# A change to a kernel

A Trainium2 kernel in raw Bass. Each change is traced through the code before it is run; then its result is given, and at the end why.

## The inputs

From the reference program:

~~~python
D_MODEL = 1024
BATCH = 1
SEQ = 256
DEPTH = 2
CTX_LEN = 256
GRID_W = 64
HEAD_DIM = 64
ROPE_THETA = 10000.0
EPS = 1e-6
NEG_INF = -1e30
D_FF = 2816
N_BRANCH = 4
BRANCH_W = 256
WA_Q_HEADS = 4
WA_KV_HEADS = 2
WA_WINDOW = 128
WA_BLOCK = 128
NA_HEADS = 4
NA_ROWS = 8
NA_COLS = 16
NA_QCOLS = 16
NA_KCOLS = 32
GA_Q_HEADS = 4
GA_KV_HEADS = 2
GA_BLOCK = 128
SSM_HEADS = 4
SSM_HEAD_DIM = 64
SSM_GROUPS = 2
SSM_STATE = 128
SSM_CONV = 5
SSM_CHUNK = 128
SSM_INNER = SSM_HEADS * SSM_HEAD_DIM
SSM_CONV_CH = SSM_INNER + 2 * SSM_GROUPS * SSM_STATE
IN_SIZES = (WA_Q_HEADS * HEAD_DIM, WA_KV_HEADS * HEAD_DIM, WA_KV_HEADS * HEAD_DIM,
            NA_HEADS * HEAD_DIM, NA_HEADS * HEAD_DIM, NA_HEADS * HEAD_DIM,
            GA_Q_HEADS * HEAD_DIM, GA_KV_HEADS * HEAD_DIM, GA_KV_HEADS * HEAD_DIM,
            SSM_INNER, SSM_CONV_CH, 2 * SSM_HEADS,
            N_BRANCH * D_MODEL)
kernel_name = 'hybrid_flow_backbone'
~~~

The reference program's inputs, by name, type and shape:

~~~text
x: float32 [1, 256, 1024]
c: float32 [1, 1024]
ctx: float32 [1, 256, 1024]
c_ctx: float32 [1024]
w_mod: float32 [2, 1024, 9216]
b_mod: float32 [2, 9216]
norm_ffn1: float32 [2, 1024]
ffn1_w_gate: float32 [2, 1024, 2816]
ffn1_w_up: float32 [2, 1024, 2816]
ffn1_w_down: float32 [2, 2816, 1024]
norm_mix: float32 [2, 1024]
w_in: float32 [2, 1024, 6920]
b_gate: float32 [2, 4096]
attn_sink: float32 [2, 4]
na_rpb: float32 [2, 4, 15, 31]
qk_norm_q: float32 [2, 64]
qk_norm_k: float32 [2, 64]
ssm_conv_w: float32 [2, 5, 768]
ssm_conv_b: float32 [2, 768]
ssm_dt_bias: float32 [2, 2, 4]
ssm_a_log: float32 [2, 2, 4]
ssm_d: float32 [2, 4]
ssm_norm: float32 [2, 256]
w_branch: float32 [2, 4, 256, 1024]
w_out: float32 [2, 1024, 1024]
norm_ffn2: float32 [2, 1024]
ffn2_w_gate: float32 [2, 1024, 2816]
ffn2_w_up: float32 [2, 1024, 2816]
ffn2_w_down: float32 [2, 2816, 1024]
final_norm: float32 [1024]
~~~

## The kernel

This version passes the check below. Parts that the changes do not touch are left out, as marked.

~~~python
from contextlib import ExitStack
import math
import numpy as np
import concourse.bass as bass
from concourse import mybir
F32 = mybir.dt.float32
F32R = mybir.dt.float32r
ALU = mybir.AluOpType
ACT = mybir.ActivationFunctionType
AX_X = mybir.AxisListType.X
P = 128
LAYERS = 2
D = 1024
DC = D // P
LAT, CTX = 256, 256
TOK = LAT + CTX
# ... lines 17 to 21 left out
SCALE = HD ** -0.5
# ... lines 23 to 28 left out
AQ, AK, AV, BQ, BK, BV, CQ, CK, CV, Z, XS, SB_, SC_ = 0, 2, 3, 4, 6, 8, 10, 12, 13, 14, 16, 18, 20
# ... lines 30 to 96 left out
class Signal:
# ... lines 98 to 100 left out
    def done(self, ins, step=None):
        ins.then_inc(self.sem, self.by)
        self.count += self.by
        self.values[self.name, step] = self.count
    def mark(self, step):
        self.values[self.name, step] = self.count
    def wait(self, eng, step):
        eng.wait_ge(self.sem, self.values.get((self.name, step), self.by))
# ... lines 109 to 128 left out
HALVED = [(0, (1, 2)), (0, "out"), (0, (2, 2)), (1, (1, 2))]
# ... lines 130 to 133 left out
def plan_units():
    units, first = [], {}
    def stage(name, n, kind, rows, dmas=1):
        first[name] = len(units)
        units.extend(Unit(kind, rows, dmas) for _ in range(n))
# ... lines 139 to 160 left out
        unit.product = products
        products += unit.kind == "product"
    return units, first
def build(nc, values, x, c, ctx_tokens, c_ctx, w_mod, b_mod, norm_ffn1, ffn1_w_gate, ffn1_w_up, ffn1_w_down,
# ... lines 165 to 167 left out
    units, first = plan_units()
    product_units = [u for u, unit in enumerate(units) if unit.kind == "product"]
    ffn_weights = {1: (ffn1_w_gate, ffn1_w_up, ffn1_w_down), 2: (ffn2_w_gate, ffn2_w_up, ffn2_w_down)}
    with ExitStack() as ctx:
        def sb(name, shape, dt=F32, where=ctx):
            return where.enter_context(nc.sbuf_tensor(name, shape, dt))
        def signal(name, by=1):
            return Signal(nc, ctx, name, values, by)
        X = sb("X", [P, DC, TOK])
        h_hi = sb("h_hi", [P, DC, TOK], F32R)
        h_lo = sb("h_lo", [P, DC, TOK], F32R)
# ... lines 179 to 195 left out
        early_root = sb("early_root", [P, 8])
# ... lines 197 to 201 left out
        eps_col = sb("eps_col", [P, 1])
# ... lines 203 to 220 left out
        with ExitStack() as region:
            Q = sb("Q", [P, 8, TOK], F32, region)
# ... lines 223 to 246 left out
        unit_done = ctx.enter_context(nc.semaphore("unit_done"))
# ... lines 248 to 280 left out
        h_hi_made = signal("h_hi_made")
        h_made = signal("h_made")
        act_chain = signal("act_chain")
        dve_chain = signal("dve_chain")
        pool_chain = signal("pool_chain")
# ... lines 286 to 298 left out
        mixed = signal("mixed")
        y_stored = signal("y_stored")
# ... lines 301 to 305 left out
        gates_stored = [signal(f"gates_stored{i}", 16) for i in range(2)]
        gates_loaded = [signal(f"gates_loaded{i}", 16) for i in range(2)]
# ... lines 308 to 313 stand in the diff
        ssm_done = signal("ssm_done")
        ssm_read = signal("ssm_read")
        y_hi_made = signal("y_hi_made")
# ... lines 317 to 332 left out
        def attention_tasks(last_layer):
            return [(br, i, st, qt) for br in range(3) for i in range(2) for st in range(1 if last_layer else 2) for qt in range(2)]
        SOURCES = (2, 3, 0, 1)
        def source_turn(last_layer, step):
            return (0, 1, 2, 3, 5, 6, 7, 8)[step] if last_layer else 2 * step
        def source_at(last_layer, t):
            for step in range(8):
                if source_turn(last_layer, step) == t:
                    return step, step // 4, SOURCES[step % 4]
            return None
# ... lines 343 to 348 stand in the diff
        def gate_slot(d, k):
            if d % 2 == 0:
                return nbias[:, k, :, :].rearrange("p t c -> p (t c)")
            return probs[:, k, :]
        def last_gate(j):
            return (wa[:, 0, :], wa[:, 1, :], gstage[:, 0, :], gstage[:, 1, :])[j % 4]
# ... lines 355 to 360 stand in the diff
            return (h // 2 * HD, P + h * HD, 3 * P + h // 2 * HD)[br]
        def dve_link(dve, ins):
            dve_chain.done(ins, dve_chain.count)
            dve.wait_ge(dve_chain.sem, dve_chain.count)
        def act_link(act, ins):
            act_chain.done(ins, act_chain.count)
            act.wait_ge(act_chain.sem, act_chain.count)
        block = ctx.enter_context(nc.Block())
        def tokens(l, name):
            return LAT if l == LAYERS - 1 and name in ("q", "merge", "ffn2") else TOK
        def in_tokens(l, c):
            return tokens(l, "q") if c in QCHUNKS or c >= SC_ else TOK
        def streams(n):
            return range(n // LAT)
# ... lines 375 to 391 left out
        def next_norm(l, name):
            if name == (1, 2):
                return (l, "mix"), TOK
            if name == "out":
                return (l, 2), tokens(l, "ffn2")
# ... lines 397 to 408 left out
        def stream_cols(st):
            return slice(st * LAT, (st + 1) * LAT)
# ... lines 411 to 427 left out
        def _(sp):
# ... lines 429 to 433 left out
            def load(u, i, per, *sources):
                unit = units[u]
                if u >= SLOTS or not isinstance(i, int):
                    old = units[u - SLOTS + per[0]]
                    if old.kind == "mod":
                        sp.wait_ge(unit_done, u - SLOTS + 1 + i * per[0])
# ... lines 440 to 455 left out
            for l in range(LAYERS):
                if l == 0:
                    for j in range(MOD_FIRST):
                        unit = units[first["mod"] + j]
                        if j >= SLOTS:
                            sp.wait_ge(unit_done, j - SLOTS + 1)
# ... lines 462 to 494 left out
        def split_hi(act, n, i=0, per=(0, 0)):
# ... lines 496 to 502 left out
            act.activation(w_hi[n % 2][:, 0:unit.rows, :], raw[unit.slot][:, 0:unit.rows, :], ACT.Copy).then_inc(hi_made, 1)
        def split_lo(dve, n, i=0, per=(0, 0)):
            if n >= len(product_units):
                return
            unit = units[product_units[n]]
            dve.wait_ge(hi_made, n + 1 + i * per[1])
            if n >= 2:
                dve.wait_ge(unit_done, product_units[n - 2] + 1 + i * per[0])
            dve.tensor_tensor(w_lo[n % 2][:, 0:unit.rows, :], raw[unit.slot][:, 0:unit.rows, :],
                              w_hi[n % 2][:, 0:unit.rows, :].bitcast(F32), ALU.subtract).then_inc(lo_made, 1)
# ... lines 513 to 522 left out
        def _(pe):
            def product(u, i, per, *terms):
                unit = units[u]
# ... lines 526 to 539 left out
                mm.then_inc(unit_done, 1)
            def hi_pass(u, psum, n):
                unit = units[u]
                s = unit.product % 2
                pe.wait_ge(hi_made, unit.product + 1)
                for k in range(DC):
                    pe.matmul(psum, w_hi[s][:, k, :], h_hi[:, k, 0:n], start=(k == 0), stop=False)
                    mm = pe.matmul(psum, w_hi[s][:, k, :], h_lo[:, k, 0:n], start=False, stop=False)
                mm.then_inc(hi_used, 1)
            def lo_pass(u, psum, n):
                unit = units[u]
                s = unit.product % 2
                pe.wait_ge(lo_made, unit.product + 1)
# ... lines 553 to 558 stand in the diff
                s = unit.product % 2
# ... lines 560 to 566 stand in the diff
                        if d == 0:
                            y_made.wait(pe, (l, 2 * k + c))
                        row = w_hi[s][:, 2 * k + c, :]
# ... lines 570 to 577 left out
                mm.then_inc(unit_done, 1)
            def first_pair(a, b, n, key, between=None):
                pe.wait_ge(lo_made, units[a[0]].product + 1 + a[1] * a[2][1])
                for st in streams(n):
                    cols = stream_cols(st)
                    last = st == streams(n)[-1]
                    behind = 2 if last else 4
                    for step in range(DC + behind):
                        if (st, step) == (0, 4) and key != (0, 1) and n > LAT:
                            sum_squares(key, 1)
                        for which, ((u, _, _), k) in enumerate(((a, step), (b, step - behind))):
                            if not 0 <= k < DC:
                                continue
                            if which == 0:
                                h_made.wait(pe, (*key, k, st))
                            s = units[u].product % 2
                            psum, hi, lo = bank[which][:, cols], h_hi[:, k, cols], h_lo[:, k, cols]
# ... lines 595 to 598 left out
                            if (which, st, k) == (1, 0, 0):
                                pe.wait_ge(lo_made, units[b[0]].product + 1 + b[1] * b[2][1])
                            mm = pe.matmul(psum, w_lo[s][:, k, :], hi, start=False, stop=(k == DC - 1))
                            if k == DC - 1 and last:
                                mm.then_inc(unit_done, 1)
                                if which == 0 and between:
                                    between()
            def h_rhs(n):
                return lambda k: (h_hi[:, k, 0:n], h_lo[:, k, 0:n])
            def sum_squares(key, st):
                cols = stream_cols(st)
                (summed if key == (0, 1) else pooled).wait(pe, (key, DC - 2, st))
                pe.matmul(sum_bank(key, st)[:, cols], const("ones"), wb[:, 1, cols], start=True, stop=False)
# ... lines 612 to 614 left out
            def modulation(i, j):
# ... lines 616 to 623 left out
                mm.then_inc(unit_done, 1)
# ... lines 625 to 630 left out
            def sum_macs(u):
                for g in sum_after.get(u, ()):
# ... lines 633 to 635 left out
                    elif l == 0 and chunk0 == 3 * DC:
                        vectors.wait(pe, (0, "gate"))
# ... lines 638 to 669 left out
            def down(l, ffn, part, n):
# ... lines 671 to 673 left out
                for d in range(sweep_steps(l, (ffn, part))):
                    if a0 + d >= 2:
                        pe.wait_ge(added, a0 + d - 1)
                    cols = stream_cols(d // DC) if (l, (ffn, part)) in HALVED else slice(0, n)
# ... lines 678 to 753 left out
            for l in range(LAYERS):
                last_layer = l == LAYERS - 1
# ... lines 756 to 793 left out
                n_tasks = len(tasks)
# ... lines 795 to 820 left out
                def mix(job):
                    br, i, st, _ = tasks[2 * job]
                    if job >= 1:
                        y_stored.wait(pe, (l, job - 1))
# ... lines 825 to 852 left out
                last_source = source_turn(last_layer, 7)
                for t in range(mixer_turns(last_layer)):
                    if 1 <= t <= n_tasks:
                        turn(t - 1)
                    if t < n_tasks:
                        score(t)
                    for j, idx in enumerate(gates_at(last_layer, t)):
# ... lines 860 to 862 left out
                        if j == 0:
                            if t >= 2 and t % 2 == 0 and t // 2 <= n_tasks // 2:
                                mix(t // 2 - 1)
                            found = source_at(last_layer, t - 1)
                            if found:
                                state_output(*found)
                            found = source_at(last_layer, t)
# ... lines 870 to 877 left out
                for d in range(DC):
                    if d + AHEAD < DC:
                        j = d + AHEAD
                        gate_open.wait(pe, (l, STORED + j - 1))
                        hi_pass(first["gate", l, j], bank[6][:, 0:n], n)
                        lo_pass(first["gate", l, j], bank[6][:, 0:n], n)
# ... lines 884 to 886 left out
                u0, a0 = first["out", l], add_first[l, "out"]
                for d in range(sweep_steps(l, "out")):
# ... lines 889 to 897 stand in the diff
                    up(l, 2, part, n)
                    down(l, 2, part, n)
# ... lines 900 to 907 left out
        def _(act):
            def square(key, k, st):
                if k >= 2:
                    pooled.wait(act, (key, max(k - 2, 1), st))
                squares.done(act.activation(wa[:, k % 2, stream_cols(st)], X[:, k, stream_cols(st)], ACT.Square), (key, k, st))
# ... lines 913 to 917 left out
            def root(key, psum_signal, step, psum, dst, scale):
                psum_signal.wait(act, step)
                roots.done(act.activation(dst, psum, ACT.Sqrt, bias=eps_col[0:psum.shape[0], 0:1], scale=scale), key)
            def norm_root(key, st):
                root((key, st), sums, (key, st), sum_bank(key, st)[:, stream_cols(st)], rstd[:, stream_cols(st)], 1.0 / D)
                if key[0] != "final" and key != (0, 1):
                    vectors.wait(act, (key[0], "rest" if key[1] == 2 or key == (0, "mix") else "in"))
            def norm_hi(key, k, st):
                normed.wait(act, (*key, k, st))
                h_hi_made.done(act.activation(h_hi[:, k, stream_cols(st)], wa[:, k % 2, stream_cols(st)], ACT.Identity,
# ... lines 928 to 933 left out
            def up(l, ffn, part, n):
                u0, c0 = first["up", l, ffn, part], inner_first[l, ffn, part]
                n0 = units[u0].product
                def body(i):
                    straight = isinstance(i, int)
                    for j in range(4):
# ... lines 940 to 942 left out
                        if j % 2 == 0:
                            act.wait_ge(unit_done, u0 + j + 1 + i * 4)
# ... lines 945 to 947 left out
                        if j % 2 == 1:
                            act.wait_ge(inner_made, i * 2 + (c + 1))
                            act.activation(inner_hi[:, bass.ds(i * 2 + j // 2, 1), 0:n], wb[:, (j // 2) % 2:(j // 2) % 2 + 1, 0:n],
                                           ACT.Copy).then_inc(inner_hi_made, 1)
# ... lines 952 to 972 left out
            def copy_modulation(i):
                act.wait_ge(unit_done, first["mod"] + 4 * i + 4)
                if i >= 2:
                    act.wait_ge(mod_turned, i - 1)
                act.activation(scores[:, i % 2, :], row_bank(i)[:, :], ACT.Copy).then_inc(mod_copied, 1)
# ... lines 978 to 1044 left out
            for l in range(LAYERS):
                last_layer = l == LAYERS - 1
# ... lines 1047 to 1083 left out
                for pos, c in enumerate(IN_ORDER):
                    n = in_tokens(l, c)
                    split_hi(act, units[u0 + pos].product + 2)
                    act.wait_ge(unit_done, u0 + pos + 1)
                    src = bank[pos % 4][:, 0:n]
                    if XS <= c < XS + 6:
# ... lines 1090 to 1094 left out
                        ins = act.activation(padded[i % 2][:, 0:n // LAT, 2:2 + LAT], src.rearrange("p (s t) -> p s t", t=LAT), ACT.Copy)
                    else:
                        ins = act.activation(chunk(c)[:, 0:n], src, ACT.Silu if c in (Z, Z + 1) else ACT.Copy)
# ... lines 1098 to 1102 left out
                n_tasks = len(tasks)
                def open_gate(idx, written, psum):
                    k, d = idx // DC, idx % DC
                    act.wait_ge(unit_done, written + 1)
# ... lines 1107 to 1110 left out
                    else:
# ... lines 1112 to 1115 left out
                        if d >= 4:
                            merged.wait(act, (l, d - 4))
                        dst = last_gate(d)
                    gate_open.done(act.activation(dst[:, 0:n], psum, ACT.Tanh, scale=0.5,
                                                  bias=vec1[:, l, V_BGATE + idx:V_BGATE + idx + 1]), (l, idx))
                def copy_turned(t):
                    _, _, st, qt = tasks[t]
                    k0 = 0 if st == 0 else 2
                    for hh in range(2):
# ... lines 1125 to 1127 left out
                        turned_copied.done(act.activation(turned_probs[hh][:, k0:4, qt * P:(qt + 1) * P],
                                                          bank[2 + hh][:, 0:(4 - k0) * P].rearrange("p (k q) -> p k q", q=P), ACT.Copy), (l, t, hh))
                def exponents(t):
                    br, i, st, qt = tasks[t]
                    nk = TOK if st == 0 else CTX
                    for hh in range(2):
# ... lines 1134 to 1138 left out
                        ins = act.activation(probs[:, s, 0:nk], bank[hh][:, 0:nk], ACT.Exp, bias=smax[:, s, 1:2], scale=SCALE, accum_out=smax[:, s, 2:3])
                        if br == 0:
                            sunk.done(act.activation(smax[:, s, 3:4], sink8[:, h:h + 1], ACT.Exp, bias=smax[:, s, 1:2], scale=SCALE), (l, t, hh))
                        exped.done(ins, (l, t, hh))
                def decays(step, g, s):
                    st = s // 2
                    for hh in range(2):
# ... lines 1146 to 1153 left out
                        if not (last_layer and st == 1):
# ... lines 1155 to 1158 left out
                def store_y(job):
                    br, i, st, _ = tasks[2 * job]
                    mixed.wait(act, (l, job))
                    y_stored.done(act.activation(chunk((AQ, BQ, CQ)[br] + i)[:, st * LAT:(st + 1) * LAT],
# ... lines 1163 to 1170 stand in the diff
                last_turn = mixer_turns(last_layer) - 1
                for t in range(last_turn + 1):
                    for idx in gates_at(last_layer, t - 1):
                        open_gate(idx, first["gates", l] + gates_at(last_layer, t - 1)[-1], gate_bank(idx, n))
                    if 1 <= t <= n_tasks:
                        copy_turned(t - 1)
# ... lines 1177 to 1182 stand in the diff
                        decays(*found)
                    if t == last_source + 3:
                        for g in range(2):
                            skipped.wait(act, (l, g))
                            squares.done(act.activation(wb[:, g, 0:n], chunk(Z + g)[:, 0:n], ACT.Square), (l, "ssm", g))
                    if t >= 2 and t % 2 == 0 and t // 2 <= n_tasks // 2:
# ... lines 1189 to 1200 stand in the diff
                    merged.wait(act, (l, k))
# ... lines 1202 to 1215 stand in the diff
                for part in range(len(PARTS)):
                    up(l, 2, part, n)
                    block_splits(l, (2, part), first["down", l, 2, part])
            norm_root(("final", 0), 0)
            for t in range(2):
                for half in range(2):
                    pe_start.wait(act, ("out", t, half))
                    ins = act.activation(out_rows[:, t, half * 512:(half + 1) * 512], bank[2 * t + half][:, :], ACT.Copy)
                    start_copied.done(ins, ("out", t))
        @block.vector
        def _(dve):
            def link(ins):
                dve_link(dve, ins)
            def split_h(key, n, source, k):
                h_hi_made.wait(dve, (*key, k))
                h_made.done(dve.tensor_tensor(h_lo[:, k, 0:n], source, h_hi[:, k, 0:n].bitcast(F32), ALU.subtract), (*key, k))
            def add_square_start(k):
                squares.wait(dve, ((0, 1), k, 1))
                if k == 1:
                    summed.done(dve.tensor_tensor(wb[:, 1, :], wa[:, 0, :], wa[:, 1, :], ALU.add), ((0, 1), k, 0))
                elif k > 1:
                    summed.wait(dve, ((0, 1), k - 1, 1))
                    summed.done(dve.tensor_tensor(wb[:, 1, :], wb[:, 1, :], wa[:, k % 2, :], ALU.add), ((0, 1), k, 0))
                summed.mark(((0, 1), k, 1))
            def norm_invert(key, st):
                roots.wait(dve, (key, st))
                link(dve.reciprocal(rstd[:, stream_cols(st)], rstd[:, stream_cols(st)]))
            def norm_scale(key, k, st):
                if k >= 2:
                    h_hi_made.wait(dve, (*key, k - 2, st))
                    h_made.wait(dve, (*key, k - 2, st))
                normed.done(dve.scalar_tensor_tensor(out=wa[:, k % 2, stream_cols(st)], in0=X[:, k, stream_cols(st)], scalar=gain[:, norm_vectors(key), k, st:st + 1],
                                                     in1=rstd[:, stream_cols(st)], op0=ALU.mult, op1=ALU.mult), (*key, k, st))
            def norm_lo(key, k, st):
                normed.wait(dve, (*key, k, st))
                h_hi_made.wait(dve, (*key, k, st))
                h_made.done(dve.scalar_tensor_tensor(out=h_lo[:, k, stream_cols(st)], in0=wa[:, k % 2, stream_cols(st)],
                                                     scalar=mod[:, 3 * norm_vectors(key) * DC + k, st:st + 1],
                                                     in1=h_hi[:, k, stream_cols(st)].bitcast(F32), op0=ALU.add, op1=ALU.subtract), (*key, k, st))
# ... lines 1255 to 1262 left out
            def up(l, ffn, part, n):
                u0, c0 = first["up", l, ffn, part], inner_first[l, ffn, part]
                n0 = units[u0].product
                def body(i):
                    straight = isinstance(i, int)
                    for j in range(4):
# ... lines 1269 to 1272 left out
                        if j % 2 == 1:
                            dve.wait_ge(unit_done, u0 + j + 1 + i * 4)
# ... lines 1275 to 1277 left out
                            dve.tensor_tensor(wb[:, b, 0:n], bank[j][:, 0:n], wa[:, b, 0:n], ALU.mult).then_inc(inner_made, 1)
                        if j % 2 == 1:
                            dve.wait_ge(inner_hi_made, i * 2 + (c + 1))
                            at_chunk = bass.ds(i * 2 + j // 2, 1)
                            dve.tensor_tensor(inner_lo[:, at_chunk, 0:n], wb[:, b:b + 1, 0:n],
                                              inner_hi[:, at_chunk, 0:n].bitcast(F32), ALU.subtract).then_inc(inner_lo_made, 1)
# ... lines 1284 to 1288 left out
            def multiply_add(u):
                for g, h in mac_after.get(u, ()):
# ... lines 1291 to 1296 left out
                    for k in (2 * h, 2 * h + 1):
                        row = wm[slot][:, k % 2, :]
                        if k == 0:
                            ins = dve.tensor_scalar(acc, row, cact[:, k, 0:1], None, ALU.mult)
                        else:
                            mac_dve.wait(dve, (g, k - 1))
                            ins = dve.scalar_tensor_tensor(out=acc, in0=row, scalar=cact[:, k, 0:1], in1=acc, op0=ALU.mult, op1=ALU.add)
                        mac_dve.done(ins, (g, k))
            def add_block(l, name, u0, n, gate_i):
                key, _ = next_norm(l, name)
                halved = (l, name) in HALVED
                for d in range(sweep_steps(l, name)):
# ... lines 1309 to 1313 left out
                    dve.wait_ge(unit_done, u0 + d + 1)
                    for st in [d // DC] if halved else streams(n):
                        ins = dve.scalar_tensor_tensor(out=X[:, d % DC, stream_cols(st)], in0=bank[4 + d % 2][:, stream_cols(st)],
                                                       scalar=gatev[:, gate_i, d % DC, st:st + 1],
                                                       in1=X[:, d % DC, stream_cols(st)], op0=ALU.mult, op1=ALU.add)
                    ins.then_inc(added, 1)
# ... lines 1320 to 1354 left out
            def prepare(l, step, i):
                if step in ("v", "rope", "x", "tok", "cum", "tot", "cumtok"):
                    prep_done.wait(dve, (l, step, i))
                if step == "conv":
# ... lines 1359 to 1363 left out
                    for j in range(CONV):
                        src = padded[i % 2][:, 0:nn // LAT, j:j + LAT]
                        w = vec2[:, l, V_CONVW + 6 * j + i:V_CONVW + 6 * j + i + 1]
                        if j == 0:
                            ins = dve.tensor_scalar(acc, src, w, None, ALU.mult)
                        else:
                            ins = dve.scalar_tensor_tensor(out=acc, in0=src, scalar=w, in1=acc, op0=ALU.mult, op1=ALU.add)
# ... lines 1371 to 1408 left out
                elif step == "cumtok":
                    link(dve.tensor_scalar(nct[:, :, :], bank[4][:, 0:32].rearrange("p (t r) -> p t r", t=4), -1.0, None, ALU.mult))
                    for j in range(2):
                        ins = dve.tensor_tensor(tct[:, j, :], tot[:, :], nct[:, 2 + j, :], ALU.add)
                    prepared.done(ins, (l, "cumtok", 0))
            start_loads.wait(dve, "all")
            for l in range(LAYERS):
                for g in range(2):
                    for half in range(2):
                        rows = slice(half * HD, (half + 1) * HD)
                        head = 4 * l + 2 * g + half
                        ins = dve.tensor_copy(skip_w[rows, l, g:g + 1], skip_all[rows, head:head + 1])
            link(ins)
            for l in range(LAYERS):
                last_layer = l == LAYERS - 1
                nq = tokens(l, "q")
# ... lines 1425 to 1448 left out
                for i in range(2):
                    ins = dve.memset(padded[i][:, :, 0:2], 0.0)
                    ins = dve.memset(padded[i][:, :, 2 + LAT:4 + LAT], 0.0)
# ... lines 1452 to 1460 left out
                n_tasks = len(tasks)
                def bound(t):
                    br, i, st, qt = tasks[t]
                    nk = TOK if st == 0 else CTX
                    for hh in range(2):
# ... lines 1466 to 1472 left out
                        if br == 0:
                            ins = dve.tensor_scalar(smax[:, s, 1:2], smax[:, s, 0:1], sink8[:, h:h + 1], -SCALE, ALU.max, ALU.mult)
                        else:
                            ins = dve.tensor_scalar(smax[:, s, 1:2], smax[:, s, 0:1], -SCALE, None, ALU.mult)
# ... lines 1477 to 1502 left out
                def weigh(step, g, s):
                    nn = nq if s >= 2 else LAT
                    for hh in range(2):
# ... lines 1506 to 1510 left out
                        link(dve.tensor_scalar(b, b, tok[:, s, 4 + h:5 + h], None, ALU.mult))
                        link(dve.scalar_tensor_tensor(out=f, in0=f, scalar=tok[:, s, h:h + 1], in1=b, op0=ALU.mult, op1=ALU.add))
                        cb_done.wait(dve, (l, step))
                        weighed.done(dve.tensor_tensor(weighed_by[hh][:, 0:nn], f, bank[5][:, 0:nn], ALU.mult), (l, one))
                def skip(g):
                    ssm_done.wait(dve, (l, 4 * g + 3))
                    x_g, z_g = chunk(XS + g)[:, 0:nq], chunk(Z + g)[:, 0:nq]
                    ssm_read.done(dve.scalar_tensor_tensor(out=x_g, in0=x_g, scalar=skip_w[:, l, g:g + 1], in1=bank[7][:, 0:nq],
                                                           op0=ALU.mult, op1=ALU.add), (l, "y", g))
                    ssm_read.wait(dve, (l, "y", g))
                    skipped.done(dve.tensor_tensor(z_g, x_g, z_g, ALU.mult), (l, g))
                def split_y(b):
                    y_hi_made.wait(dve, (l, b))
                    y_made.done(dve.tensor_tensor(y_lo[:, b, 0:nq], chunk(QCHUNKS[b])[:, 0:nq], y_hi[:, b, 0:nq].bitcast(F32), ALU.subtract), (l, b))
                n0 = units[first["gates", l]].product
                last_turn = mixer_turns(last_layer) - 1
                for t in range(last_turn + 1):
                    for idx in gates_at(last_layer, t - 1):
                        split_lo(dve, n0 + idx + 2)
                    found = source_at(last_layer, t - 1)
                    if found:
                        weigh(*found)
                    for g in range(2):
                        if t == source_turn(last_layer, 4 * g + 3) + 2:
                            skip(g)
                    if t < n_tasks:
                        bound(t)
                    found = source_at(last_layer, t)
                    if found:
                        decay_args(*found)
                    if t < n_tasks:
                        normalise(t)
                    if t == n_tasks:
                        roots.wait(dve, (l, "ssm"))
                        link(dve.reciprocal(rstd[:, 0:nq], rstd[:, 0:nq]))
                        for g in range(2):
# ... lines 1547 to 1581 stand in the diff
                for part in range(len(PARTS)):
                    up(l, 2, part, n)
                    add_block(l, (2, part), first["down", l, 2, part], n, 2)
            norm_invert(("final", 0), 0)
            for k in range(DC):
                normed.done(dve.scalar_tensor_tensor(out=X[:, k, 0:LAT], in0=X[:, k, 0:LAT], scalar=vec2[:, 0, V_FIN + k:V_FIN + k + 1],
                                                     in1=rstd[:, 0:LAT], op0=ALU.mult, op1=ALU.mult), ("final", k))
        @block.gpsimd
        def _(pool):
            pool.memset(eps_col[:, :], EPS)
# ... lines 1592 to 1597 left out
                src = bass.AP(row.tensor, row.offset, [[2 * NA_COLS - 1, 2 * ROWS - 1], [0, GRID_W], [1, P]])
                rows_written.done(pool.dma_start(bias_rows[l, h], src), "all")
            def accumulate(l, ffn):
# ... lines 1601 to 1607 stand in the diff
                    wm_loaded[i % 3].done(pool.dma_start(
                        wm[i % 3][:, :, :], w_mod[layer].rearrange("(k p) n -> p k n", p=P)[:, 2 * h:2 * h + 2, chunk * P:(chunk + GROUP) * P]), (g, h))
                if groups[0] == 0:
# ... lines 1611 to 1616 left out
                for i, (g, h) in enumerate(pairs):
                    if 1 in group_streams(g):
                        acc = mac_acc[g % 2][:, 1, :]
                        for k in (2 * h, 2 * h + 1):
# ... lines 1621 to 1625 left out
                            mac_pool.done(pool.tensor_tensor(acc, acc, mac_scratch(k), ALU.add), (g, k))
# ... lines 1627 to 1639 left out
                layer_loads.done(pool.dma_start(wdt_raw[:, :, :], w_in[l].rearrange("(c p) n -> p c n", p=P)[:, :, DT_COL:GATE_COL]), l)
            def neighbourhood_bias(l):
                const_loads.wait(pool, "all")
# ... lines 1643 to 1649 stand in the diff
                        src = bass.AP(bias_rows.tensor, bias_rows[l, h, ROWS - 1 - qr, 0, NA_COLS - 1:NA_COLS].offset,
                                      [[P - 1, GRID_W], [GRID_W * P, ROWS], [1, GRID_W]])
                        bias_loads.done(pool.dma_start(
# ... lines 1653 to 1655 left out
                for h, t in tiles:
                    pool_chain.done(pool.tensor_tensor(nbias[:, h, t, :], nbias[:, h, t, :], const("nvalid"), ALU.mult), (l, h, t))
                for h, t in tiles:
                    pool_chain.wait(pool, (l, h, t))
                    bias_ready.done(pool.tensor_tensor(nbias[:, h, t, :], nbias[:, h, t, :], const("nneg"), ALU.add), l)
            def mixer_transfers(l):
                n = tokens(l, "q")
                tasks = attention_tasks(l == LAYERS - 1)
# ... lines 1664 to 1670 left out
                cum_stored.wait(pool, l)
                def spread_rows(g):
                    for hh in range(2):
# ... lines 1674 to 1679 stand in the diff
                        decayed.wait(pool, (l, 7))
                        spread_rows(1)
                    gate_open.wait(pool, (l, idx))
# ... lines 1683 to 1685 left out
                for d in range(DC):
                    if d == 0:
                        bounded.wait(pool, (l, 2 * len(tasks) // 3 - 1, 1))
                    elif d == 1:
                        turned.wait(pool, (l, len(tasks) - 1, 1))
                    else:
# ... lines 1692 to 1697 stand in the diff
                    squares.wait(pool, (key, 0, st))
                    for k in range(1, DC - 1):
# ... lines 1700 to 1702 left out
                        before = wa[:, 0, stream_cols(st)] if k == 1 else wb[:, 1, stream_cols(st)]
                        pooled.done(pool.tensor_tensor(wb[:, 1, stream_cols(st)], before, wa[:, k % 2, stream_cols(st)], ALU.add), (key, k, st))
# ... lines 1705 to 1740 left out
~~~

## The check

Each version is built for the chip and then run in the instruction-level simulator with its race detector on. The run must end, and the outputs must be finite and agree with the reference within bounds. A version can fail by a data race, a semaphore race, a deadlock, NaN or inf, wrong values, a read of memory that it has not written, or a refusal by the build. The simulator fills memory that was never written with NaN and refuses most reads of bytes that still belong to an earlier tile.

## Change 1, to the kernel above

~~~diff
--- before.py
+++ after.py
@@ -308,6 +308,8 @@
         branch_done = signal("branch_done")
         merging = signal("merging")
         merged = signal("merged")
+        merged_last = signal("merged_last")
+        merged_lo = signal("merged_lo")
         decay_arg = signal("decay_arg")
         decayed = signal("decayed")
         weighed = signal("weighed")
@@ -343,6 +345,11 @@
         def gates_at(last_layer, t):
             per = 2 if last_layer else 1
             return range(min(max(per * t, 0), EARLY), min(max(per * (t + 1), 0), EARLY))
+        def y_at(last_layer, t):
+            n_tasks = len(attention_tasks(last_layer))
+            if last_layer:
+                return range(8) if t == n_tasks + 1 else ()
+            return {n_tasks + 1: range(4), n_tasks + 2: range(4, 8)}.get(t, ())
         def mixer_turns(last_layer):
             return -(-EARLY // (2 if last_layer else 1))
         spreads = (wa, spread_odd)
@@ -355,6 +362,9 @@
         def gate_bank(idx, n):
             at = (idx % 2) * LAT if n == LAT else 0
             return bank[6][:, at:at + n]
+        POOL_LOW = 3
+        def halves_at(d):
+            return {5: range(0, 4), 6: range(4, 5), 7: range(5, 6)}.get(d, ())
         def branch_bank(d, k):
             return bank[(4, 5, 7, 6)[k]] if d == 6 else bank[k]
         def value_column(br, h):
@@ -553,6 +563,11 @@
                 for k in range(DC):
                     mm = pe.matmul(psum, w_lo[s][:, k, :], h_hi[:, k, 0:n], start=False, stop=(k == DC - 1))
                 mm.then_inc(unit_done, 1)
+            def merged_low(l, k):
+                if k < POOL_LOW:
+                    merged_lo.wait(pe, (l, k))
+                else:
+                    h_made.wait(pe, (l, "merged", k) if k < DC - 1 else (l, "merged", k, 0))
             def branch_product(l, d, n):
                 u = first["branch", l, d]
                 unit = units[u]
@@ -560,7 +575,7 @@
                 pe.wait_ge(hi_made, unit.product + 1)
                 pe.wait_ge(lo_made, unit.product + 1)
                 if d > 0 and d != 6:
-                    merged.wait(pe, (l, d - 1 if d < 7 else 5))
+                    merging.wait(pe, (l, d - 1 if d < 7 else 5, 3))
                 for k in range(4):
                     psum = branch_bank(d, k)[:, 0:n]
                     for c in range(2):
@@ -889,9 +904,11 @@
                     pe.wait_ge(added, a0 + d - 1)
                     cols = stream_cols(d // DC) if (l, "out") in HALVED else slice(0, n)
                     if d == 0:
-                        merged.wait(pe, (l, 6))
+                        merging.wait(pe, (l, 6, 3))
+                    if (l, "out") in HALVED and d == DC:
+                        h_made.wait(pe, (l, "merged", DC - 1, 1))
                     product(u0 + d, 0, (0, 0), (bank[4 + d % 2][:, cols], 0, DC, lambda k: (h_hi[:, k, cols], h_lo[:, k, cols]),
-                                                (lambda k: h_made.wait(pe, (l, "merged", k))) if d == 0 else None))
+                                                (lambda k: merged_low(l, k)) if d == 0 else None))
                     between(l, "out", d)
                 n = tokens(l, "ffn2")
                 for part in range(len(PARTS)):
@@ -1163,8 +1180,10 @@
                                                  bank[4][:, 0:LAT], ACT.Copy), (l, job))
                 def split_y(b):
                     c = QCHUNKS[b]
-                    if c == Z:
+                    if c in (Z, Z + 1):
                         ssm_out.wait(act, (l, 1))
+                    else:
+                        y_stored.wait(act, (l, (b + 1) * len(streams(n)) - 1))
                     y_hi_made.done(act.activation(y_hi[:, b, 0:n], chunk(c)[:, 0:n], ACT.Copy), (l, b))
                 n0 = units[first["gates", l]].product
                 last_source = source_turn(last_layer, 7)
@@ -1177,6 +1196,8 @@
                     if t < n_tasks:
                         exponents(t)
                     now = gates_at(last_layer, t)
+                    for b in y_at(last_layer, t):
+                        split_y(b)
                     split_hi(act, n0 + now[0] + 2)
                     found = source_at(last_layer, t)
                     if found:
@@ -1189,12 +1210,9 @@
                         store_y(t // 2 - 1)
                     if t == n_tasks:
                         root((l, "ssm"), prep_done, (l, "ssm"), bank[5][:, 0:n], rstd[:, 0:n], 1.0 / 256)
-                        for b in range(4):
-                            split_y(b)
+                        act.activation(early_root[:, 6:7], eps_col[:, 0:1], ACT.Tanh)
                     for idx in now[1:]:
                         split_hi(act, n0 + idx + 2)
-                for b in range(4, 8):
-                    split_y(b)
                 for idx in gates_at(last_layer, last_turn):
                     open_gate(idx, first["gates", l] + EARLY - 1, gate_bank(idx, n))
                 def split_merged(k):
@@ -1202,14 +1220,21 @@
                     if k == 0:
                         act.wait_ge(unit_done, first["gate", l, DC - 1] + 1)
                     h_hi_made.done(act.activation(h_hi[:, k, 0:n], Q[:, k, 0:n], ACT.Copy), (l, "merged", k))
+                def split_merged_last(st):
+                    k, cols = DC - 1, stream_cols(st)
+                    merged_last.wait(act, (l, st))
+                    h_hi_made.done(act.activation(h_hi[:, k, cols], Q[:, k, cols], ACT.Copy), (l, "merged", k, st))
                 for d in range(DC):
                     j = d + AHEAD
                     if j < DC:
                         split_hi(act, units[first["gate", l, j]].product + 2)
                         open_gate(STORED + j, first["gate", l, j], bank[6][:, 0:n])
                     split_hi(act, units[first["branch", l, d]].product + 2)
-                for k in range(DC):
-                    split_merged(k)
+                    for k in halves_at(d):
+                        split_merged(k)
+                split_merged(DC - 2)
+                for st in streams(n):
+                    split_merged_last(st)
                 block_splits(l, "out", first["out", l])
                 n = tokens(l, "ffn2")
                 norm_block((l, 2), range(1) if last_layer else range(1, 2))
@@ -1547,35 +1572,55 @@
                             z_g = chunk(Z + g)[:, 0:nq]
                             ssm_out.done(dve.scalar_tensor_tensor(out=z_g, in0=z_g, scalar=vec2[:, l, V_SNORM + g:V_SNORM + g + 1],
                                                                   in1=rstd[:, 0:nq], op0=ALU.mult, op1=ALU.mult), (l, g))
-                        for b in range(4):
-                            split_y(b)
-                for b in range(4, 8):
-                    split_y(b)
+                    for b in y_at(last_layer, t):
+                        split_y(b)
                 for idx in gates_at(last_layer, last_turn):
                     split_lo(dve, n0 + idx + 2)
+                def add_last(k, cols):
+                    d = DC - 1
+                    merging.wait(dve, (l, d, k))
+                    gate = (gate_slot(d, k) if k < 3 else last_gate(d))[:, cols]
+                    ins = dve.tensor_tensor(Q[:, d, cols], Q[:, d, cols], gate, ALU.add)
+                    if k < 3:
+                        link(ins)
+                def merge_last(st):
+                    d, cols = DC - 1, stream_cols(st)
+                    if st == 0:
+                        add_last(2, slice(0, nq))
+                        dve.wait_ge(unit_done, first["branch", l, d] + 1)
+                    gate = last_gate(d)[:, cols]
+                    link(dve.scalar_tensor_tensor(out=gate, in0=gate, scalar=1.0, in1=branch_bank(d, 3)[:, cols], op0=ALU.add, op1=ALU.mult))
+                    merged_last.done(dve.tensor_tensor(Q[:, d, cols], Q[:, d, cols], gate, ALU.add), (l, st))
                 for d in range(DC):
                     if d + AHEAD < DC:
                         split_lo(dve, units[first["gate", l, d + AHEAD]].product + 2)
                     gates_loaded[d % 2].wait(dve, (l, d))
                     gate_open.wait(dve, (l, STORED + d))
-                    for k in range(4):
+                    for k in range(4 if d < DC - 1 else 3):
                         gate = (gate_slot(d, k) if k < 3 else last_gate(d))[:, 0:nq]
                         if k < 3:
                             branch_done.wait(dve, (l, d, k))
                         else:
                             dve.wait_ge(unit_done, first["branch", l, d] + 1)
+                        if d == DC - 1 and k == 2:
+                            add_last(1, slice(0, nq))
                         to = Q[:, d, 0:nq] if k == 0 else gate
                         merging.done(dve.scalar_tensor_tensor(out=to, in0=gate, scalar=1.0, in1=branch_bank(d, k)[:, 0:nq],
                                                               op0=ALU.add, op1=ALU.mult), (l, d, k))
-                    for k in range(1, 4):
-                        merging.wait(dve, (l, d, k))
-                        ins = dve.tensor_tensor(Q[:, d, 0:nq], Q[:, d, 0:nq], (gate_slot(d, k) if k < 3 else last_gate(d))[:, 0:nq], ALU.add)
-                        if k < 3:
-                            link(ins)
-                    merged.done(ins, (l, d))
-                    split_lo(dve, units[first["branch", l, d]].product + 2)
-                for k in range(DC):
-                    split_h((l, "merged"), nq, Q[:, k, 0:nq], k)
+                    if d < DC - 1:
+                        split_lo(dve, units[first["branch", l, d]].product + 2)
+                    for k in halves_at(d):
+                        if k >= POOL_LOW:
+                            split_h((l, "merged"), nq, Q[:, k, 0:nq], k)
+                split_h((l, "merged"), nq, Q[:, DC - 2, 0:nq], DC - 2)
+                for st in streams(nq):
+                    merge_last(st)
+                split_lo(dve, units[first["branch", l, DC - 1]].product + 2)
+                for st in streams(nq):
+                    cols = stream_cols(st)
+                    h_hi_made.wait(dve, (l, "merged", DC - 1, st))
+                    h_made.done(dve.tensor_tensor(h_lo[:, DC - 1, cols], Q[:, DC - 1, cols], h_hi[:, DC - 1, cols].bitcast(F32), ALU.subtract),
+                                (l, "merged", DC - 1, st))
                 add_block(l, "out", first["out", l], nq, 1)
                 n = tokens(l, "ffn2")
                 norm_block((l, 2), range(1) if last_layer else range(1, 2))
@@ -1601,7 +1646,7 @@
                 groups = MAC_PHASES[l, ffn]
                 pairs = [(g, h) for g in groups for h in range(DC // 2)]
                 if ffn == 2:
-                    merged.wait(pool, (l, 7))
+                    merged_last.wait(pool, (l, streams(tokens(l, "merge"))[-1]))
                 def load(i):
                     g, h = pairs[i]
                     layer, chunk = MAC_GROUPS[g]
@@ -1643,7 +1688,7 @@
                 if l == 0:
                     rows_written.wait(pool, "all")
                 else:
-                    merged.wait(pool, (l - 1, 7))
+                    merged_last.wait(pool, (l - 1, streams(tokens(l - 1, "merge"))[-1]))
                 for h in range(4):
                     for qr in range(ROWS):
                         t, a = qr // 2, qr % 2
@@ -1674,6 +1719,15 @@
                         for r in range(2):
                             row = cum_rows[l, 4 * r + 2 * g + hh, 0:1]
                             spread.done(pool.dma_start(spreads[hh][:, r, :], bass.AP(row.tensor, row.offset, [[0, P], [1, TOK]])), (l, g))
+                def add_branches(d):
+                    for k in range(1, 4):
+                        merging.wait(pool, (l, d, k))
+                        gate = (gate_slot(d, k) if k < 3 else last_gate(d))[:, 0:n]
+                        ins = pool.tensor_tensor(Q[:, d, 0:n], Q[:, d, 0:n], gate, ALU.add)
+                        if k < 3:
+                            pool_chain.done(ins, (l, d, k, "merge"))
+                            pool_chain.wait(pool, (l, d, k, "merge"))
+                    merged.done(ins, (l, d))
                 spread_rows(0)
                 for idx in range(STORED):
                     if idx == 6:
@@ -1692,6 +1746,12 @@
                         merged.wait(pool, (l, d - 2))
                     for k in range(3):
                         gates_loaded[d % 2].done(pool.dma_start(gate_slot(d, k)[:, 0:n], gate_rows[l, k * DC + d, :, 0:n]), (l, d))
+                    if d == 6:
+                        for k in range(POOL_LOW):
+                            h_hi_made.wait(pool, (l, "merged", k))
+                            merged_lo.done(pool.tensor_tensor(h_lo[:, k, 0:n], Q[:, k, 0:n], h_hi[:, k, 0:n].bitcast(F32), ALU.subtract), (l, k))
+                    if d >= 1:
+                        add_branches(d - 1)
             def add_squares(l, name):
                 key, n = next_norm(l, name)
                 for st in streams(n):
~~~

### Trace

1. The hunks in order.
- Two new signals, `merged_last` and `merged_lo`.
- `y_at` names the turns in which y is split.
- `POOL_LOW = 3` and `halves_at` spread the merged splits over d = 5, 6, 7.
- PE: `merged_low`; branch products wait on `merging` (l, d-1, 3); "out" waits on `merging` (l, 6, 3), plus a second-half wait for chunk 7.
- ACT: `split_y` gains y_stored waits and moves to `y_at`; a Tanh goes into `early_root[:, 6:7]`; merged splits move into the d loop; chunk 7 is split per stream.
- DVE: merge adds for d < 7 are removed; d = 7 keeps its own in `add_last` and `merge_last`; the h_lo split keeps chunks 3 to 7.
- Pool: `accumulate` and `neighbourhood_bias` wait on `merged_last`; `add_branches` does the adds for d = 0 to 6; h_lo chunks 0 to 2 are made at d = 6.

2. Are the `y_at` turns reached? Layer 0 has 3·2·2·2 = 24 tasks, so turns 25 and 26; the last layer has 12, so turn 13. `mixer_turns` is EARLY, or ceil(EARLY/2). EARLY's line is left out; it must be at least 27. The printed `STORED + j` with `k * DC + d`, k < 3, makes STORED 24, and the early gates then hold AHEAD more. AHEAD is not printed; `last_gate(j)` rotates four slots, which fits 3 or 4. Nothing printed contradicts 27 or 28.

3. Can `split_y` read a chunk too early? `y_stored.wait(act, (l, (b + 1) * len(streams(n)) - 1))`: in layer 0, b = 0 gives job 1, b = 5 gives job 11; jobs run br, i, st, so job 2b+1 is that chunk's second stream. In the last layer b gives job b. Job 11 is stored on ACT at t = 24, before t = 26; job 5 at t = 12, before 13. For Z and Z+1, `ssm_out` (l, 1) comes from DVE at t = n_tasks, one turn earlier than the wait. No cycle. DVE reads through `y_hi_made`.

4. Merged chunks 0 to 6: who adds, and after what? `add_branches(d)` runs in Pool iteration d+1. It waits `merging` (l, d, k) for k = 1, 2, 3; (l, d, 1) is past (l, d, 0), so `Q[:, d]` is already written. Adds 1 and 2 are closed by `pool_chain`, whose only visible user is Pool. The last add gives `merged` (l, d). All operands (Q, nbias, probs, wa, gstage) are SBUF, which Pool may touch; no PSUM operand is among them. The cores split by partition, and every chained access stays in its own partitions.

5. Are the gate slots safe? In iteration d, Pool waits `merged` (l, d-2), recorded in iteration d-1, then loads `gate_slot(d, k)`, whose previous user was d-2. For d = 2 that is `merged` 0 from iteration 1; for d = 7 it is `merged` 5 from iteration 6. For `last_gate`, ACT waits `merged` (l, d-4), so j = 4 needs Pool's read of wa[:, 0] for d = 0 to end, and j = 7 needs d = 3. DVE's in-place writes came before through `merging`.

6. PE's weaker wait: can a branch overwrite a bank still read? Up to d = 6 only DVE's `merging` instructions read the branch results in those banks; Pool reads the SBUF results. Branch 1 waits `merging` (l, 0, 3), after all four bank reads. Branch 7 uses banks 0 to 3, last read for d = 5, and waits (l, 5, 3). "out" step 0 uses bank 4, read by d = 6, k = 0, and waits (l, 6, 3). `merge_last` still reads bank 3 while out runs in banks 4 and 5, so the banks do not meet.

7. Does the interleaving deadlock? ACT at d = 5 runs `split_merged(0..3)`. Chunk 0 waits the last gate unit, which PE issues at iteration 7-AHEAD. `merged` 3 comes from Pool iteration 4 and needs DVE d = 3 only. Pool at d = 6 issues its gate loads first, then waits `h_hi_made` 0 to 2, which ACT gives at d = 5. DVE at d = 5 ends with `split_lo` (branch 7) and then chunk 3, also from ACT d = 5. DVE d = 6 needs loads issued before Pool's waits; chunk 4 needs `merged` 4, Pool iteration 5. DVE d = 7 needs chunk 5: `merged` 5, Pool iteration 6, from `merging` 5. `merged` 6 comes from iteration 7, from `merging` 6. ACT d = 7 splits the second out product, which needs branch 7 done, and branch 7 needs (l, 5, 3) and a `lo_made` issued at DVE d = 5. No cycle appears.

8. Chunk 7 on DVE. At k = 2 `add_last(1)` waits `merging` (7, 1), adds and links. `merging` (7, 2) follows. `merge_last(0)` runs `add_last(2)`, which waits (7, 2) and links; it waits the branch unit, forms the gate product and links, then adds and signals `merged_last`. Stream 1 uses the other columns of the same completed sums. `merging` (7, 3) no longer exists; no printed wait asks for it. The same holds for `merged` (l, 7), whose three printed waits moved; any wait in a left-out line cannot be judged. ACT's `split_merged_last` waits each stream, DVE then waits `h_hi_made`.

9. Do PE's out reads find every byte? Chunks 0 to 2 wait `merged_lo`, whose producer waited `h_hi_made`; 3 to 6 wait `h_made`; 7 waits stream 0. In layer 0 steps 0 to 7 read stream 0 only, and at d = 8 the wait is `(l, "merged", 7, 1)`. In the last layer `streams(256)` has one stream and the single wait suffices. Keys match their `done` calls.

10. Can the early splits overwrite h while gates still read it? ACT's chunk 0 waits `unit_done` of gate 7, the last reader; later chunks follow on ACT. Pool and DVE write h_lo only after `h_hi_made`, so they inherit this wait. Pool writes h_lo as F32R with `h_hi` bitcast to F32, in the same form as DVE's split.

11. Does `merged_last` cover Pool's own reads for `accumulate` and `neighbourhood_bias`? DVE runs `split_h(6)` before `merge_last`, and it needs ACT's chunk 6, which waited `merged` 6. So all gate readers are finished when `merged_last` fires. Pool's h_lo reads of Q are covered for later reuse by PE's `merged_lo` waits, then `unit_done`. `range[-1]` gives 1 or 0, both recorded.

12. `early_root[:, 6:7]`: eight columns, so in bounds; `eps_col` was already read by the earlier root. No printed line reads column 6.

13. Weighing: the riskiest new access is Pool's add into `Q[:, d]` with gate slots reloaded two iterations later, and `merged` (l, d-2) before the load closes it. The h_lo parts split between Pool and DVE close through `merged_lo` and `h_made`. What stays open is the value of AHEAD and waits in left-out lines. The forecast is a pass.

Verdict before the run: it passes the check (chance of passing: 80 in 100).

### Result

The version passed the check. It also gave the right result on a Trainium2 chip.

## Why change 1 passed

A near version failed with a data race:

~~~text
RaceCondition: Single-core race (core 0)
READ(Q) without proper synchronization with prior op WRITE(Q) which is Activation instruction #1307, but this READ is only synchronized with Activation instructions through #1305.
Prior Instruction I-18593 : ACT Activation wait:S[mixed]>=18 out=[dt.float32@Q_set+2560:[[4096, 128], [1, 256]]] in=[dt.float32@bank4_set:[[512, 128], [1, 256]], 0, 1, 0] func=ActivationFunctionType.Copy  update:S[y_stored]++1
Current Instruction I-18610 : ACT Activation out=[dt.float32r@y_hi_set+2560:[[4096, 128], [1, 256]]] in=[dt.float32@Q_set+2560:[[4096, 128], [1, 256]], 0, 1, 0] func=ActivationFunctionType.Copy  update:S[y_hi_made]++1
~~~

From that version to this one:

~~~diff
--- before.py
+++ after.py
@@ -1181,6 +1181,8 @@
                 def split_y(b):
                     c = QCHUNKS[b]
-                    if c == Z:
+                    if c in (Z, Z + 1):
                         ssm_out.wait(act, (l, 1))
+                    else:
+                        y_stored.wait(act, (l, (b + 1) * len(streams(n)) - 1))
                     y_hi_made.done(act.activation(y_hi[:, b, 0:n], chunk(c)[:, 0:n], ACT.Copy), (l, b))
                 n0 = units[first["gates", l]].product
~~~

The tightest place is `split_y` on ACT, which reads `chunk(c)` that ACT itself wrote in `store_y`. The change moves the last-layer splits to turn `n_tasks + 1` = 13, one turn after job 5 is stored at turn 12.

The near version lacks the `else` branch. Its message pairs a Copy that waits `S[mixed]>=18` and writes `Q_set+2560` with a Copy that reads `Q_set+2560` into `y_hi_set+2560`. 2560 is 5·512, so b = 5; layer 0 has 12 jobs and the last layer 6, so 18 is the last layer's job 5. Job 5 alone is uncovered there: before `mix(5)` PE waits `y_stored` of job 4, and ACT's wait on `mixed` inherits that for jobs 0 to 4.

The added `y_stored.wait(act, (l, (b + 1) * len(streams(n)) - 1))` gives job 5 for b = 5, and job 11 in layer 0. Z and Z + 1 wait `ssm_out` instead.

The deciding rule shows in the message: the check counts a ScalarE read as ordered after a ScalarE write only through a wait or an explicit drain, not by issue order. The Trainium skill's VectorE page measured stale reads between two consecutive instructions of one engine, with one ScalarE case, and found that one intervening VectorE instruction removed them. In the kernel before the change, b = 5 was split after the turn loop; which wait covered it there is not printed. Whether the near version misreads on a chip was not run.

The trace in hindsight. The forecast was right. Step 3 decided it: it asks "Can `split_y` read a chunk too early?", quotes the `y_stored` wait and counts job 11 and job 5 correctly. It does not say why ACT must wait for its own write, which the near version's race shows; step 13 named Pool's adds into `Q[:, d]` as riskiest instead. One detail of step 3 is false: `ssm_out` (l, 1) comes one turn before the wait only in the last layer; in layer 0 it comes at turn 24 and Z is split at turn 26, two turns later, which does no harm. Step 2 rested on AHEAD and EARLY, which are not printed, and step 8 on left-out waits; the pass settles that no left-out wait blocks the run or leaves a race. It does not settle that none names a key no longer recorded, since `self.values.get((self.name, step), self.by)` gives such a wait the signal's first value.

To carry over. When a change moves a read closer to a write by the same ScalarE queue, check that a semaphore wait covers that exact last write, since a wait inherited through another engine may reach only the write before it.
